# A change to a kernel

A Trainium2 kernel in Tile. Each change is traced through the code before it is run; then its result is given, and at the end why.

## The inputs

From the reference program:

~~~python
D_MODEL = 1024
BATCH = 1
SEQ = 1024
DEPTH = 1
ROPE_THETA = 10000.0
RMS_EPS = 1e-6
NEG_INF = -1e30
MLA_HEADS = 8
MLA_Q_RANK = 256
MLA_KV_RANK = 128
MLA_NOPE_DIM = 64
MLA_ROPE_DIM = 32
MLA_V_DIM = 64
MLA_QK_DIM = MLA_NOPE_DIM + MLA_ROPE_DIM
MLA_WIDTH = MLA_HEADS * MLA_V_DIM
Q_BLOCK = 128
DIL_CONFIGS = ((128, 1), (512, 4), (2048, 16))
DIL_GROUPS = len(DIL_CONFIGS)
DIL_HEADS_PER_GROUP = 8
DIL_HEAD_DIM = 64
DIL_HEADS = DIL_GROUPS * DIL_HEADS_PER_GROUP
DIL_QKV_WIDTH = DIL_HEADS * DIL_HEAD_DIM
DIL_WIDTH = DIL_HEADS_PER_GROUP * DIL_HEAD_DIM
IN_SPLITS = (MLA_Q_RANK, MLA_KV_RANK, MLA_ROPE_DIM, MLA_WIDTH,
             DIL_QKV_WIDTH, DIL_QKV_WIDTH, DIL_QKV_WIDTH, DIL_WIDTH,
             D_MODEL, D_MODEL)
IN_WIDTH = sum(IN_SPLITS)
kernel_name = "hybrid_mla_dilated_gated_encoder"
_drawn_inputs = setup_inputs
def setup_inputs(seed: int = 0) -> dict:
    key = jax.random.key(seed)
    ks = jax.random.split(key, 14)
    f32 = jnp.float32
    def normal(k, shape, fan_in):
        return jax.random.normal(k, shape, f32) * fan_in ** -0.5
    def gain(k, shape):
        return 1.0 + 0.02 * jax.random.normal(k, shape, f32)
    x = jax.random.normal(ks[0], (BATCH, SEQ, D_MODEL), f32)
    positions = jnp.broadcast_to(jnp.arange(SEQ, dtype=jnp.int32)[None, :], (BATCH, SEQ))
    return {
        "x": x,
        "positions": positions,
        "attn_norm_g": gain(ks[1], (DEPTH, D_MODEL)),
        "w_in": normal(ks[2], (DEPTH, D_MODEL, IN_WIDTH), D_MODEL),
        "b_gate": 0.02 * jax.random.normal(ks[3], (DEPTH, 2 * D_MODEL), f32),
        "mla_q_norm_g": gain(ks[4], (DEPTH, MLA_Q_RANK)),
        "mla_kv_norm_g": gain(ks[5], (DEPTH, MLA_KV_RANK)),
        "w_uq": normal(ks[6], (DEPTH, MLA_Q_RANK, MLA_HEADS * MLA_QK_DIM), MLA_Q_RANK),
        "w_ukv": normal(ks[7], (DEPTH, MLA_KV_RANK, MLA_HEADS * (MLA_NOPE_DIM + MLA_V_DIM)), MLA_KV_RANK),
        "w_o_mla": normal(ks[8], (DEPTH, MLA_WIDTH, D_MODEL), MLA_WIDTH),
        "w_o_dil": normal(ks[9], (DEPTH, DIL_WIDTH, D_MODEL), DIL_WIDTH),
        "w_out": normal(ks[10], (DEPTH, D_MODEL, D_MODEL), D_MODEL),
        "final_norm_g": gain(ks[11], (D_MODEL,)),
    }
def setup_inputs(seed=0):
    import zlib
    import numpy as np
    out = dict(_drawn_inputs(seed))
    spreads = {}
    factors = {'attn_norm_g': 8.0,
     'b_gate': 21.74,
     'mla_q_norm_g': 8.0,
     'mla_kv_norm_g': 8.0,
     'final_norm_g': 8.012}
    for name, (base, spread) in spreads.items():
        noise = np.random.default_rng([zlib.crc32(name.encode()), seed]).standard_normal(out[name].shape)
        drawn = base * np.exp(spread * noise) if base else spread * noise
        out[name] = __import__('jax').numpy.asarray(drawn.astype(out[name].dtype))
    for name, factor in factors.items():
        out[name] = (out[name] * factor).astype(out[name].dtype)
    return out
~~~

## The kernel

This version passes the check below. Parts that the changes do not touch are left out, as marked.

~~~python
from contextlib import ExitStack
import numpy as np
import concourse.bacc as bacc
import concourse.bass as bass
import concourse.tile as tile
from concourse import mybir
from concourse.bass_utils import run_bass_kernel_spmd
F32 = mybir.dt.float32
F32R = mybir.dt.float32r
I32 = mybir.dt.int32
AF = mybir.ActivationFunctionType
ALU = mybir.AluOpType
AX = mybir.AxisListType
PSUM = bass.MemoryType.PSUM
DRAM = bass.MemoryType.DRAM
S = 1024
D = 1024
EPS = 1e-6
NEG = -8e30
MAGIC = 12582912.0
INV_2PI = 0.15915493667125702
C_2PI = (6.28125, 0.0019350051879882812, 3.019915981956753e-07, 2.5579538487363607e-12)
PI_LO = 3.1415925
# ... lines 24 to 37 stand in the diff
            next(gen)
        except StopIteration as e:
            return e.value
class Net:
    def __init__(self, tc, a):
        self.tc, self.nc, self.a = tc, tc.nc, a
        self.owed = 0.0
    def feed(self, n):
        self.owed += n
        while self.owed >= 1:
            self.owed -= 1
            if self.manual:
                next(self.fill, None)
                continue
            with self.tc.issue_after(self.anchor.ins):
                next(self.fill, None)
    def dma(self, out, in_):
        out, in_ = (x.bitcast(F32) if x.dtype == F32R else x for x in (out, in_))
        self.nc.sync.dma_start(out=out, in_=in_)
    def mm3(self, out, lh, ll, rh, rl, start, stop, skip=False):
        mm = self.nc.tensor.matmul
        mm(out, lh, rh, start=start, stop=False, skip_group_check=skip)
        mm(out, lh, rl, start=False, stop=False, skip_group_check=skip)
        return mm(out, ll, rh, start=False, stop=stop, skip_group_check=skip)
    def split(self, raw, h, l, sub):
        self.nc.scalar.copy(out=h, in_=raw)
        sub.tensor_tensor(out=l, in0=raw, in1=h.bitcast(F32), op=ALU.subtract)
    def wload(self, src):
        raw = self.wp.tile([128, 8, 128], F32, name="w_raw")
        self.dma(raw, src)
        return raw
    def wtile(self, src, wp=None, n=8, bufs=4, raw=None):
        if raw is None:
            raw = self.wp.tile([128, 8, 128], F32, name="w_raw")
            self.dma(raw[:, :n], src)
        wp = wp or self.wp
        w = []
        for k in range(0, n, 4):
            m = min(4, n - k)
            h = wp.tile([128, 4, 128], F32R, name="w_h", bufs=bufs)
            l = wp.tile([128, 4, 128], F32R, name="w_l", bufs=bufs)
            self.split(raw[:, k:k + m], h[:, :m], l[:, :m], self.nc.gpsimd)
            w.append((h, l))
        return w
    def at(self, w, i):
        return tuple(x[:, i % 4] for x in w[i // 4])
    def proj_steps(self, w, half, pool):
        ps = pool.tile([128, 512], F32, name="pj")
        t = slice(half * 512, half * 512 + 512)
        for kc in range(8):
            self.mm3(ps, *self.at(w, kc), self.hTh[:, kc, t], self.hTl[:, kc, t], kc == 0, kc == 7)
            if kc < 7:
                yield
        return ps
    def constants(self, cp):
        nc, a = self.nc, self.a
        t = cp.tile([128, 1], F32, name="warm")
        nc.vector.memset(t, 0.0)
# ... lines 96 to 98 left out
        self.ident, self.ga, self.gq, self.hb, self.iv = c[:, 0:128], c[:, 128:136], c[:, 136:139], c[:, 139:155], c[:64, 155:156]
    def rsqrt(self, x, scale, pool, n):
# ... lines 101 to 103 left out
        v.tensor_scalar(out=x, in0=x, scalar1=scale, scalar2=EPS, op0=ALU.mult, op1=ALU.add)
# ... lines 105 to 111 left out
    def rsqrt_half(self, x, pool):
        v = self.nc.vector
        y, u = (pool.tile([128, 1], F32, name=f"rs_{c}") for c in "yu")
        self.nc.scalar.activation(out=y, in_=x, func=AF.Sqrt, scale=2.0)
# ... lines 116 to 127 left out
    def latent_proj(self, lp, wl, xp, pj):
# ... lines 129 to 135 left out
        for half in range(2):
            ps = [pj.tile([128, 512], F32, name="pj") for _ in range(4)]
            todo = []
            for kc in range(8):
# ... lines 140 to 144 left out
                for t in range(4):
                    todo.append((kc, t))
# ... lines 147 to 158 left out
            if half == 0:
                v.tensor_scalar(out=self.hb, in0=self.hb, scalar1=0.5, scalar2=None, op0=ALU.mult)
    def token_factors(self, xp, pp):
# ... lines 162 to 169 left out
        pt = pp.tile([128, 512], F32, name="pj")
# ... lines 171 to 175 left out
        self.dma(self.R, flat.partition_broadcast(128))
# ... lines 177 to 201 left out
    def rope(self, pa, pb, cos, sin, tp):
        nc = self.nc
        v = nc.vector
        m = [tp.tile([128, 512], F32, name=f"rope_m{i}") for i in range(4)]
# ... lines 206 to 226 left out
        for half in range(2):
# ... lines 228 to 253 left out
            m = tp.tile([64, 512], F32, name="rope_m0")
# ... lines 255 to 296 left out
    def dil_v(self, g, quad, tp, pj):
        nc, a = self.nc, self.a
        w = []
        for kk in range(2):
            raw = self.wp.tile([128, 4, 256], F32, name="w_raw")
            self.dma(raw, a["wv"][g * 2 + quad, kk])
            for k in range(0, 4, 2):
# ... lines 304 to 307 left out
                w.append((h, l))
        for t in range(8):
# ... lines 310 to 316 left out
            if g < 2:
# ... lines 318 to 320 left out
                x = slice(quad * 512, quad * 512 + 512)
# ... lines 322 to 326 left out
            else:
                st = tp.tile([128, 4, 64], F32, name="dv_s2")
                nc.scalar.mul(st, pv, f)
                self.dma(self.dv[2][128 * t:128 * t + 128, quad * 256:quad * 256 + 256], st.rearrange("p h d -> p (h d)"))
# ... lines 331 to 336 left out
            y = {}
            for i in range(2):
                for k in range(2):
                    x = y[i, k] = tp.tile([128, 512], F32, name=f"y{i}{k}", bufs=2)
                    c = kc + 4 * k
                    self.dma(x, a["xt"][i, :, c])
                    nc.scalar.mul(x, x, self.ga[:, c:c + 1])
            p.tensor_tensor(out=y[1, 1], in0=y[1, 0], in1=y[1, 1], op=ALU.add)
            p.tensor_tensor(out=y[1, 0], in0=y[0, 0], in1=y[1, 0], op=ALU.subtract)
            p.tensor_tensor(out=y[0, 0], in0=y[1, 1], in1=y[0, 0], op=ALU.subtract)
            p.tensor_tensor(out=y[0, 1], in0=y[0, 1], in1=y[0, 0], op=ALU.subtract)
            for i, x in enumerate((y[1, 1], y[0, 0], y[1, 0], y[0, 1])):
                self.split(x, self.sh[i][:, kc], self.sl[i][:, kc], nc.vector)
    def block_loads(self, n, item):
        raw = [self.raw_pools[n % 2].tile([128, 8, 128], F32, name="w_raw", bufs=2) for _ in range(2)]
        for i in range(2):
            self.dma(raw[i], self.a["wt"][item[0] + i])
        self.blk[n] = {(k, i): raw[i][:, 4 * k:4 * k + 4] for k in range(2) for i in range(2)}
    def block_minus(self, j, items):
        n, k = divmod(j, 7)
        if n < len(items) and k in (2, 3, 4, 6):
            b = self.blk[n]
            out, x, y = {2: ((0, 0), (0, 1), (0, 0)), 3: ((0, 1), (1, 1), (0, 1)), 4: ((0, 0), (1, 1), (0, 0)), 6: ((1, 0), (1, 0), (0, 0))}[k]
            self.nc.gpsimd.tensor_tensor(out=b[out], in0=b[x], in1=b[y], op=ALU.subtract)
    def block_operand(self, j, items):
        n, k = divmod(j, 7)
        if n < len(items):
            wp = (self.wp, self.wpx)[j % 2]
            h = wp.tile([128, 4, 128], F32R, name="w_h", bufs=4)
            l = wp.tile([128, 4, 128], F32R, name="w_l", bufs=4)
            self.split(self.blk[n][((0, 0), (1, 0), (0, 0), (0, 1), (0, 0), (1, 1), (1, 0))[k]], h, l, self.nc.gpsimd)
            self.opd[j] = h, l
    def block_product(self, j, ps):
        k = j % 7
        hx = lambda i, c: tuple(x[:, 4 * c:4 * c + 4, 512 * i:512 * i + 512] for x in (self.hTh, self.hTl))
        act = (lambda: hx(0, 0), lambda: hx(0, 1), lambda: self.s[0], lambda: self.s[2], lambda: self.s[1], lambda: self.s[3], lambda: hx(1, 1))[k]()
        w = self.opd.pop(j)
        out = ps["abcdacd"[k]]
        for kc in range(4):
            self.mm3(out, w[0][:, kc], w[1][:, kc], act[0][:, kc], act[1][:, kc], k < 4 and kc == 0, k in (1, 4, 5, 6) and kc == 3, skip=True)
    def block_steps(self, n, item, ps, tp):
        nc = self.nc
        v, act = nc.vector, nc.scalar
        a, b, c, d = (ps[x] for x in "abcd")
        tmp = {}
        def copied(i, x):
            tmp[i] = tp.tile([128, 512], F32, name="st_c", bufs=2)
            act.copy(out=tmp[i], in_=x)
        def both():
            tmp["t"] = tp.tile([128, 512], F32, name="st_t")
            v.tensor_tensor(out=tmp["t"], in0=d, in1=tmp[1], op=ALU.add)
        add = lambda x, i: v.tensor_tensor(out=x, in0=x, in1=tmp[i], op=ALU.add)
        steps = {
            2: [lambda: copied(0, a)],
            3: [lambda: add(b, 0)],
            4: [lambda: copied(1, c)],
            5: [both],
            6: [lambda: copied(2, a), lambda: add(a, "t")],
# ... lines 395 to 400 stand in the diff
        off = 64 if (g == 0 and which) else 0
        st = {}
        def tiles(half):
            for i in range(2):
                if g < 2:
                    st[i, half] = tp.tile([128, 2, 512], F32R, name=f"dq_st{i}{half}")
                else:
                    st[i, half] = st[i, 0] if half else tp.tile([128, S], F32, name=f"dq_st{i}0")
        def rope(half, pa, pb):
            c512 = slice(half * 512, half * 512 + 512)
            cos, sin = self.cos_d[:, c512], self.sin_d[:, c512]
            m = []
            def sines():
                for i, x in enumerate((pb, pa)):
                    m.append(tp.tile([128, 512], F32, name=f"rope_m{i}"))
                    v.tensor_tensor(out=m[i], in0=x, in1=sin, op=ALU.mult)
            def cosines():
                for x in (pa, pb):
                    v.tensor_tensor(out=x, in0=x, in1=cos, op=ALU.mult)
            def sums():
                v.tensor_tensor(out=pa, in0=pa, in1=m[0], op=ALU.subtract)
                v.tensor_tensor(out=pb, in0=pb, in1=m[1], op=ALU.add)
            return sines, cosines, sums
        def views(half, i, x):
            if g == 0:
                return x, [st[i, half][:, p] for p in range(2)]
            if g == 1:
                return x.rearrange("p (m r) -> p r m", r=4), [st[i, half][:, p].rearrange("p (r m) -> p r m", r=4) for p in range(2)]
            return x.rearrange("p (m b e) -> p e b m", b=8, e=2), [st[i, half].rearrange("p (e b m) -> p e b m", e=2, b=8)[:, :, :, 32 * half:32 * half + 32]]
        def high(half, o):
            tiles(half)
            for i in range(2):
                x, y = views(half, i, o[i])
                for e in ((slice(None),) if g < 2 else (0, 1)):
                    ix = (slice(None), e) if g == 2 else slice(None)
                    act.copy(out=y[0][ix], in_=x[ix])
        def low(half, o):
            if g < 2:
                for i in range(2):
                    x, y = views(half, i, o[i])
                    v.tensor_tensor(out=y[1], in0=x, in1=y[0].bitcast(F32), op=ALU.subtract)
        def store(half):
            for i in range(2):
                for j in range(4):
                    x = slice(32 * j, 32 * j + 32)
                    if g < 2:
# ... lines 447 to 453 stand in the diff
        put(8, r0[2])
        put(9, r1[0])
        put(10, lambda: high(0, (b, c)))
        put(10, r1[1])
        put(11, r1[2])
        put(11, lambda: low(0, (b, c)))
        put(12, lambda: high(1, (d, a)))
        put(12, lambda: store(0))
        put(12, lambda: low(1, (d, a)))
        put(13, lambda: store(1))
        return steps
    def blocks(self, items, tp, pp):
        self.blk, self.opd = {}, {}
        self.raw_pools = (self.wp, tp)
        self.s = [(h, l) for h, l in zip(self.sh, self.sl)]
        places = 7 * len(items)
        steps, ps = {}, {}
        for n in range(2):
            self.block_loads(n, items[n])
        for j in range(LEAD):
            self.block_minus(j, items)
            self.block_operand(j, items)
        self.block_minus(LEAD, items)
        with self.tc.manual_schedule():
            for x in range(1, places + 14):
                n, k = divmod(x - 1, 7)
                j = x - 1
                if j < places:
                    if k == 0:
                        ps[n] = {c: pp.tile([128, 512], F32, name=f"st_{c}{n % 2}") for c in "abcd"}
                        steps[n] = self.block_steps(n, items[n], ps[n], tp)
                    self.block_product(j, ps[n])
                todo = []
                for m, y in ((n, k + 1), (n - 1, k + 8)):
                    if m in steps:
                        todo += steps[m].pop(y, [])
                for f in todo:
                    f()
                self.block_operand(j + LEAD, items)
                self.block_minus(j + LEAD + 1, items)
                if j == places - 9:
                    self.raw = [self.wload(self.a["wt"][T_ZM + i]) for i in ZG[:2]]
                if j == places - 3:
                    self.ahead = self.wtile(None, raw=self.raw.pop(0))
                if k == 2 and n + 2 < len(items):
                    self.block_loads(n + 2, items[n + 2])
    def piece(self, src, j, half, zj, br, x, z):
        c = slice(half * 512, half * 512 + 512)
        self.dma(x, src[j][:, c])
        self.dma(z, self.zs[zj][:, c])
        self.nc.vector.tensor_tensor(out=x, in0=x, in1=z, op=ALU.mult)
        self.split(x, br[0][:, j, c], br[1][:, j, c], self.nc.gpsimd)
    def fillers(self):
        nc, tc, a = self.nc, self.tc, self.a
        todo = [(j, half) for j in range(4) for half in range(2)]
        with tc.tile_pool(name="zt", reuse_waits="tile", bufs=2, side="right") as tp:
            z_tile = lambda: tp.tile([128, 512], F32, name="zg_z")
            t_tile = lambda: tp.tile([128, 512], F32, name="zg_t")
            tiles = ZG
            src = lambda n: a["wt"][T_ZM + tiles[n]]
            raw, ahead = self.raw, self.ahead
            def after(i, half, ps):
                z, t = z_tile(), t_tile()
                c = slice(half * 512, half * 512 + 512)
                yield nc.vector.tensor_tensor(out=z, in0=ps, in1=self.R[:, c], op=ALU.mult)
                if i < 8:
                    yield nc.scalar.activation(out=t, in_=z, func=AF.Tanh, scale=0.5)
# ... lines 521 to 523 left out
                else:
                    yield nc.scalar.activation(out=t, in_=z, func=AF.Tanh, scale=0.5, bias=self.hb[:, i - 8:i - 7])
                    yield self.dma(self.gt[i - 8][:, c], t)
            self.tail = None
            for n, i in enumerate(tiles):
                w = ahead
                for half in range(2):
                    ps = self.pj.tile([128, 512], F32, name="pj")
                    t = slice(half * 512, half * 512 + 512)
                    for kc in range(8):
                        self.mm3(ps, *self.at(w, kc), self.hTh[:, kc, t], self.hTl[:, kc, t], kc == 0, kc == 7)
                        if half == 0 and kc == 0 and n + 2 < len(tiles):
                            raw.append(self.wload(src(n + 2)))
# ... lines 537 to 564 left out
        t_tile = lambda: self.ot.tile([128, 512], F32, name="gate")
# ... lines 566 to 574 left out
                if todo and todo[0][0] < self.mla_done:
                    j, h2 = todo.pop(0)
                    self.piece(self.ma, j, h2, j, self.brm, x_tile(), t_tile())
                yield
        while todo:
            while todo[0][0] >= self.mla_done:
                yield
            j, h2 = todo.pop(0)
            self.piece(self.ma, j, h2, j, self.brm, x_tile(), t_tile())
        for dt in range(8):
            if dt % 2 == 0:
                w = self.wtile(a["wom"][dt // 2], n=6)
            for half in range(2):
                c = slice(512 * half, 512 * half + 512)
                t, ps = yield from self.o_proj(0, dt, half, w, dt % 2 * 3, range(3), self.brm, t_tile(), self.pj)
                nc.vector.scalar_tensor_tensor(out=t, in0=t, scalar=1.0, in1=ps, op0=ALU.add, op1=ALU.mult)
                nc.gpsimd.tensor_tensor(out=m1[dt, half], in0=t, in1=m1[dt, half], op=ALU.add)
                self.early.append((half, dt))
                yield
                if self.stop:
                    return
    def o_proj(self, i, dt, half, w, w0, js, br, t, pp, w3=None):
        c = slice(512 * half, 512 * half + 512)
        ps = pp.tile([128, 512], F32, name="pj")
        self.dma(t, self.gt[8 * i + dt][:, c])
        for j in js:
            wh, wl = self.at(w3, dt) if j == 3 and w3 else self.at(w, w0 + j)
            self.mm3(ps, wh, wl, br[0][:, j, c], br[1][:, j, c], j == js[0], j == js[-1])
            if j < js[-1]:
                yield
        return t, ps
    def mla_attention(self, ap, pp):
        nc = self.nc
        v = nc.vector
        for pair in range(4):
            num = [self.bp.tile([128, 512], F32, name=f"num{i}") for i in range(2)]
            nm = ap.tile([128, 2, 8], F32, name="m_nm", bufs=2)
            den = ap.tile([128, 2, 8], F32, name="m_den", bufs=2)
            for hh in range(2):
                h = pair * 2 + hh
                q = self.op.tile([96, 2, S], F32R, name="op_a", bufs=2)
                k = self.op.tile([96, 2, S], F32R, name="op_b", bufs=2)
                vv = self.op.tile([128, 8, 128], F32R, name="op_c", bufs=2)
                self.dma(q[0:64], self.qn[64 * h:64 * h + 64])
                for c in range(2):
                    self.dma(q[64 + 16 * c:80 + 16 * c], self.qr[c][16 * h:16 * h + 16])
                self.dma(k[0:64], self.kn[64 * h:64 * h + 64])
                self.dma(k[64:96], self.kp)
                self.dma(vv, self.mv.rearrange("(c p) x -> p c x", p=128)[:, :, 128 * h:128 * h + 128])
                for u in range(4):
                    if u % 2 == 0:
                        av = self.avp.tile([128, 512], F32, name="av2")
                    P = []
                    for b2 in range(2):
                        qb = u * 2 + b2
                        qs = slice(128 * qb, 128 * qb + 128)
                        s = self.sp2.tile([128, S], F32, name="s_mla")
                        for kb in range(2):
# ... lines 633 to 639 stand in the diff
                    if hh and u % 2:
                        r = self.mla_factors(pair, u // 2, den, ap, pp)
                    a_out = av[:, 256 * (u % 2):256 * (u % 2) + 256]
                    for cp in range(4):
                        pt = pp.tile([128, 512], F32, name="pt", bufs=NB_PT)
                        for c2 in range(2):
                            for b2 in range(2):
# ... lines 647 to 653 stand in the diff
                        for c2 in range(2):
                            kc = cp * 2 + c2
                            s = slice(c2 * 256, c2 * 256 + 256)
                            nc.tensor.matmul(a_out, vv[:, kc], ph[:, s], start=kc == 0, stop=False)
                            nc.tensor.matmul(a_out, vv[:, kc], pl[:, s], start=False, stop=kc == 7)
                    if u % 2 == 1:
                        self.av_sum(av, num[u // 2][64 * hh:64 * hh + 64], ap)
                        if hh:
                            if pair == 3:
                                while self.brm is None:
                                    next(self.fill)
                            self.mla_finish(pair, u // 2, num, r, ap)
            self.mla_done = pair + 1
    def mla_factors(self, pair, half, den, ap, pp):
        nc = self.nc
        v = nc.vector
        d = ap.tile([128, 2, 4], F32, name="m_d", bufs=2)
        v.tensor_scalar(out=d, in0=den[:, :, 4 * half:4 * half + 4], scalar1=2.0, scalar2=None, op0=ALU.mult)
        v.reciprocal(out=d, in_=d)
        tp = pp.tile([128, 512], F32, name="pt", bufs=NB_PT)
        nc.tensor.transpose(tp[:8, :128], d.rearrange("p h b -> p (h b)"), self.ident)
        ds = ap.tile([128, 512], F32, name="av_t", bufs=2)[:8, :128]
        nc.scalar.copy(out=ds, in_=tp[:8, :128])
        self.dma(self.mr[pair, half].rearrange("h (b t) -> (h b) t", t=128), ds)
        r = ap.tile([128, 512], F32, name="bc", bufs=NB_BC)
        for hh in range(2):
            self.dma(r[64 * hh:64 * hh + 64], self.mr[pair, half, hh].partition_broadcast(64))
        return r
    def mla_finish(self, pair, half, num, r, ap):
        nc = self.nc
        c = slice(512 * half, 512 * half + 512)
        x = num[half]
        if pair < 3:
            nc.gpsimd.tensor_tensor(out=x, in0=x, in1=r, op=ALU.mult)
            self.dma(self.ma[pair][:, c], x)
            return
        z = ap.tile([128, 512], F32, name="bc", bufs=NB_BC)
        self.dma(z, self.zs[3][:, c])
        nc.gpsimd.tensor_tensor(out=z, in0=z, in1=r, op=ALU.mult)
        nc.vector.tensor_tensor(out=x, in0=x, in1=z, op=ALU.mult)
        self.split(x, self.brm[0][:, 3, c], self.brm[1][:, 3, c], nc.vector)
    def av_sum(self, av, out, ap, view=None):
        nc = self.nc
        t = ap.tile([128, 512], F32, name="av_t", bufs=2)[:64]
        nc.scalar.copy(out=t, in_=av[64:128])
        i0, i1 = av[0:64], t
        if view is not None:
            i0, i1 = view(i0), view(i1)
        nc.vector.tensor_tensor(out=out, in0=i0, in1=i1, op=ALU.add)
    def soft_block(self, s, mask, p, st, g, hh, b):
        nc = self.nc
        nm, den = st[:, g, 0, hh, b:b + 1], st[:, g, 1, hh, b:b + 1]
        nc.vector.tensor_tensor_reduce(out=p, in0=s, in1=mask, op0=ALU.add, op1=ALU.min, scale=-0.125, scalar=3e38, accum_out=nm)
        nc.scalar.activation(out=p, in_=p, func=AF.Exp, scale=-1.0, bias=nm, accum_out=den)
    def dil_head(self, pair, g, hh, st, nums, ap, dx, pp):
        nc = self.nc
        mm = nc.tensor.matmul
        h = 2 * pair + hh
# ... lines 712 to 725 left out
        def unit(u):
# ... lines 727 to 741 left out
            def maxima():
                p = x["p"] = dx.tile([128, 512], F32, name="p", bufs=3)
                for i in range(2):
# ... lines 745 to 747 left out
                    nc.vector.tensor_tensor_reduce(out=p[:, c], in0=x["s"][:, c], in1=mask, op0=ALU.add, op1=ALU.min, scale=-0.125, scalar=3e38, accum_out=st["st"][:, g, 0, hh, b:b + 1])
            def exponentials():
                for i in range(2):
# ... lines 751 to 753 left out
                    nc.scalar.activation(out=p, in_=p, func=AF.Exp, scale=-1.0, bias=nm, accum_out=den)
            def transposes():
                pt = pp.tile([128, 512], F32, name="pt", bufs=NB_PT)
# ... lines 757 to 805 left out
    def dil_classes(self, pair, st, nums, ap, dx, pp):
# ... lines 807 to 810 left out
        def load_qk():
            q = o["q"] = self.op.tile([128, 2, 8, 2, 64], F32, name="op_b", bufs=2)
            k = o["k"] = self.op.tile([128, 2, 8, 64], F32, name="op_a", bufs=2)
            for hh in range(2):
                h = 2 * pair + hh
# ... lines 816 to 820 left out
        def load_v():
            vz = o["v"] = self.op.tile([128, 16, 2, 64], F32, name="op_c", bufs=2)
            for hh in range(2):
                r, c = slice(64 * hh, 64 * hh + 64), slice(128 * pair + 64 * hh, 128 * pair + 64 * hh + 64)
                nc.gpsimd.memset(vz[r, :, 1 - hh], 0.0)
                self.dma(vz[r, :, hh], self.dv[2].rearrange("(j u) x -> j u x", u=16)[:, :, c])
        def unit(u):
# ... lines 828 to 842 left out
            def exponentials():
                nc.scalar.activation(out=x["p"], in_=x["p"], func=AF.Exp, scale=0.125)
            def transposes():
                pt = pp.tile([128, 512], F32, name="pt", bufs=NB_PT)
# ... lines 847 to 868 left out
    def dil_attention(self, ap, dx, pp):
        items, units, ends = [], [], {}
        for pair in range(4):
            st, nums = {}, {}
            for g in range(2):
                for hh in range(2):
                    items.append(self.dil_head(pair, g, hh, st, nums, ap, dx, pp))
            items.append(self.dil_classes(pair, st, nums, ap, dx, pp))
            ends[len(items) - 1] = self.combine(pair, st, nums, ap, dx, pp)
        for n, it in enumerate(items):
            for k, x in enumerate(it[2]):
                units.append((*x, n if k == len(it[2]) - 1 else None))
# ... lines 881 to 890 left out
        for t in range(-2, N + 11):
# ... lines 892 to 900 left out
            self.feed(DIL_FEED[g])
# ... lines 902 to 904 left out
            self.feed(DIL_FEED[g])
            do(t - 1, 5)
            if 1 <= t <= N:
                last = units[t - 1][-1]
                if last is not None:
                    if last + 2 < len(items):
                        items[last + 2][1]()
                    for k, f in ends.get(last, {}).items():
                        later.setdefault(t + 1 + k, []).append(f)
            for f in later.pop(t, []):
                f()
    def combine(self, pair, st, nums, ap, dx, pp):
# ... lines 917 to 929 left out
        def statistics():
            tp = pp.tile([128, 512], F32, name="pt", bufs=NB_PT)
# ... lines 932 to 934 left out
            self.dma(self.sd[pair].rearrange("g a h (b t) -> (g a h b) t", t=128), ts)
        def by_token():
            sn = o["sn"] = dx.tile([16, 3, 4, 64], F32, name="c_sn", bufs=1)
            for g in range(3):
                n = DIL[g]
                src = self.sd[pair, g].rearrange("a h t -> (a h t)")
# ... lines 941 to 958 left out
        def quotients():
# ... lines 960 to 964 left out
            self.dma(self.rr[pair].rearrange("y (x t) -> x y t", t=64), w[:, 0:3].rearrange("p g h t -> p (g h) t"))
        def spread(half, gs):
            c = slice(512 * half, 512 * half + 512)
            for g in gs:
                r = o[g, half] = ap.tile([128, 512], F32, name="bc", bufs=NB_BC)
                for h in range(2):
                    self.dma(r[64 * h:64 * h + 64], self.rr[pair, 2 * g + h, c].partition_broadcast(64))
        def weighted(half, gs):
# ... lines 973 to 977 left out
            if half and 2 in gs:
                self.dma(self.da[pair], nums[0])
# ... lines 980 to 982 left out
    def output(self, pp):
        nc, a, tc = self.nc, self.a, self.tc
        v = nc.vector
        with tc.tile_pool(name="w3", reuse_waits="tile", bufs=1) as w3p, tc.tile_pool(name="mg", reuse_waits="tile", bufs=1) as mp, tc.tile_pool(name="wo", reuse_waits="tile", bufs=1) as wp:
# ... lines 987 to 989 left out
            gates = [mp.tile([128, 512], F32, name="gate", bufs=5) for _ in range(5)]
# ... lines 991 to 1010 left out
            for n, (half, dt) in enumerate(order):
                c = slice(512 * half, 512 * half + 512)
                t = gates.pop() if gates else mp.tile([128, 512], F32, name="gate", bufs=5)
                if not early(half, dt):
                    if dt // 2 not in w:
                        w[dt // 2] = self.wtile(a["wom"][dt // 2], n=6)
                    t, ps = run_all(self.o_proj(0, dt, half, w[dt // 2], dt % 2 * 3, range(4), self.brm, t, pp, w3))
                else:
                    t, ps = run_all(self.o_proj(0, dt, half, None, 0, [3], self.brm, t, pp, w3))
# ... lines 1020 to 1026 left out
            with tc.tile_pool(name="fin", reuse_waits="tile", bufs=2) as tp:
# ... lines 1028 to 1034 left out
                def part(t, x, ss, i, lo, hi):
                    cs, ts = slice(lo, hi), slice(128 * t, 128 * t + 128)
                    oh, ol = (y[:, :, lo % 512:(hi - 1) % 512 + 1] for y in wo[lo // 512])
                    ps = pp.tile([128, 512], F32, name="pj")[:, :hi - lo]
# ... lines 1039 to 1063 left out
    def run(self):
        tc, nc = self.tc, self.nc
        with ExitStack() as ctx:
            dp = ctx.enter_context(tc.tile_pool(name="dram", bufs=1, space=DRAM))
            dt = lambda name, shape, d=F32: dp.tile(list(shape), d, name=name)
            self.qn, self.kn = dt("s_qn", (512, 2, S), F32R), dt("s_kn", (512, 2, S), F32R)
            self.qr, self.kp = dt("s_qr", (2, 128, 2, S), F32R), dt("s_kp", (32, 2, S), F32R)
            self.mv = dt("s_mv", (S, 1024), F32R)
            self.dq = [dt(f"s_dq{g}", (8, 2, 32, 2 if g < 2 else 1, S), F32R if g < 2 else F32) for g in range(3)]
            self.dk = [dt(f"s_dk{g}", (8, 2, 32, 2 if g < 2 else 1, S + (128 if g == 0 else 0)), F32R if g < 2 else F32) for g in range(3)]
            self.dv = [dt("s_dv0", (S + 128, 1024), F32R), dt("s_dv1", (S, 1024), F32R), dt("s_dv2", (S, 512))]
            self.zs, self.gt = dt("s_zs", (8, 128, S)), dt("s_gt", (16, 128, S))
            self.ma, self.da = dt("s_ma", (4, 128, S)), dt("s_da", (4, 128, S))
            self.mr, self.sd, self.rr = dt("s_mr", (4, 2, 2, 512)), dt("s_sd", (4, 3, 2, 2, S)), dt("s_rr", (4, 6, S))
            cp = ctx.enter_context(tc.tile_pool(name="const", reuse_waits="tile", bufs=1))
            self.constants(cp)
            self.rs, self.cst = dt("s_rs", (8, 128)), dt("s_cs", (64, 2, S))
            self.rcol = cp.tile([128, 8], F32, name="rcol")
            self.ht_pool = ExitStack()
            self.end_pools = ExitStack()
            self.brm_pool = ExitStack()
            self.wp = ctx.enter_context(tc.tile_pool(name="wp", reuse_waits="tile", bufs=2, side="right"))
            hp = self.ht_pool.enter_context(tc.tile_pool(name="ht", reuse_waits="tile", bufs=1, side="right"))
            self.R = hp.tile([128, S], F32, name="R")
            self.hTh = hp.tile([128, 8, S], F32R, name="hT_h")
            self.hTl = hp.tile([128, 8, S], F32R, name="hT_l")
            with tc.tile_pool(name="wpx", reuse_waits="tile", bufs=2, side="right") as self.wpx, tc.tile_pool(name="cosd", reuse_waits="tile", bufs=1, side="right") as dpool, ExitStack() as sums:
                with tc.tile_pool(name="pj_a", reuse_waits="tile", bufs=NB_A, space=PSUM) as pj, tc.tile_pool(name="dvp", reuse_waits="tile", bufs=3, side="right") as vp:
                    with tc.tile_pool(name="lp", reuse_waits="tile", bufs=1) as lp, tc.tile_pool(name="pj_l", reuse_waits="tile", bufs=8 - NB_A, space=PSUM) as pl:
                        with tc.tile_pool(name="wl", reuse_waits="tile", bufs=1) as wl, tc.tile_pool(name="xp", reuse_waits="tile", bufs=3) as xp:
                            self.latent_proj(lp, wl, xp, pj)
                            self.tables(xp)
                            self.token_factors(xp, pl)
                            m = cp.tile([128, 896], F32, name="masks")
                            for x, y, n in ((0, 1024, 256), (256, 896, 128), (384, 256, 512)):
                                self.dma(m[:, x:x + n], self.a["masks"][:, y:y + n])
                            self.mask0 = m[:, 64:320], m[:, 384:640], m[:, 640:896]
                            self.mask1 = m[:, 128:384], m[:, 0:256]
                        with tc.tile_pool(name="cosm", reuse_waits="tile", bufs=1) as mpool, tc.tile_pool(name="up", reuse_waits="tile", bufs=1) as lp:
                            self.cos_m, self.sin_m = self.table(mpool, "cs_m", 32)
                            self.cos_d, self.sin_d = self.table(dpool, "cs_d", 0)
                            up = self.up_weights(lp)
                            with tc.tile_pool(name="lt", reuse_waits="tile", bufs=2) as tp:
                                self.latents(up, lp, tp, pl)
                            self.dil_v(0, 0, vp, pj)
                            self.dil_v(0, 1, vp, pj)
                    sp = sums.enter_context(tc.tile_pool(name="sums", reuse_waits="tile", bufs=1))
                    with tc.tile_pool(name="bs", reuse_waits="tile", bufs=1) as tp:
                        self.block_sums(sp, tp)
                        self.dil_v(1, 0, vp, pj)
                    for g, quad in ((1, 1), (2, 0), (2, 1)):
                        self.dil_v(g, quad, vp, pj)
                    for x in (self.cos_d, self.sin_d):
                        for half in range(2):
                            c = slice(512 * half, 512 * half + 512)
                            nc.gpsimd.tensor_tensor(out=x[:, c], in0=x[:, c], in1=self.R[:, c], op=ALU.mult)
                    z = vp.tile([128, 8, 64], F32, name="zero", bufs=1)
                    nc.gpsimd.memset(z, 0.0)
                    for r in (0, S + 64):
                        self.dma(self.dv[0][r:r + 64].rearrange("r (a b) -> (r a) b", b=512), z.rearrange("p a b -> p (a b)"))
# ... lines 1124 to 1130 stand in the diff
            self.manual, self.whole = True, False
            self.fill = self.fillers()
            with tc.tile_pool(name="op", reuse_waits="tile", bufs=1) as self.op, tc.tile_pool(name="ap", reuse_waits="tile", bufs=1) as ap:
                with tc.tile_pool(name="dx", reuse_waits="tile", bufs=1) as dx, tc.tile_pool(name="pj_b", reuse_waits="tile", bufs=2, space=PSUM) as self.pj, \
                        tc.tile_pool(name="at_s", reuse_waits="tile", bufs=1, space=PSUM) as self.sp, tc.tile_pool(name="av_b", reuse_waits="tile", bufs=2, space=PSUM) as self.avp:
                    self.pt0 = [dx.tile([128, 19 * 128], F32R, name=f"pt0_{c}") for c in "hl"]
                    for x in self.pt0:
                        nc.gpsimd.memset(x.bitcast(F32).rearrange("p (s q) -> p s q", q=128)[:, 0:19:9], 0.0)
                    with tc.manual_schedule():
                        self.dil_attention(ap, dx, pp)
                        while not self.whole:
                            next(self.fill)
                        run_all(self.tail)
                        self.manual, self.tail = False, None
                self.pj = at.enter_context(tc.tile_pool(name="pj_c", reuse_waits="tile", bufs=1, space=PSUM))
                self.avp = at.enter_context(tc.tile_pool(name="av_c", reuse_waits="tile", bufs=NB_AV, space=PSUM))
                with tc.tile_pool(name="brd", reuse_waits="tile", bufs=1) as self.bp, tc.tile_pool(name="at_s2", reuse_waits="tile", bufs=2, space=PSUM) as self.sp2:
                    self.p_first = [self.bp.tile([128, S], F32, name="p", bufs=3)]
                    self.brd = [self.bp.tile([128, 4, S], F32R, name=f"brd_{c}") for c in "hl"]
                    self.dil_done = True
                    self.mla_attention(ap, pp)
                    self.stop = True
                    for _ in self.fill:
                        pass
            at.close()
            with tc.tile_pool(name="yo", reuse_waits="tile", bufs=5, space=PSUM) as py:
                self.output(py)
            self.end_pools.close()
def _layout(inputs):
    f = np.ascontiguousarray
    w = np.asarray(inputs["w_in"])[0].reshape(8, 128, 8096)
    ar = np.arange
    def cols(c):
        return f(w[:, :, c].transpose(1, 0, 2))
    tiles = [416 + 128 * i + ar(128) for i in range(4)]
    tiles += [5536 + 128 * i + ar(128) for i in range(4)]
    tiles += [6048 + 128 * i + ar(128) for i in range(16)]
    for g in range(3):
        for quad in range(2):
            for base in (928, 2464):
                for c in range(2):
                    tiles.append(np.concatenate([base + (g * 8 + quad * 4 + j) * 64 + c * 32 + ar(32) for j in range(4)]))
    wv = np.stack([cols(4000 + i * 256 + ar(256)).reshape(128, 2, 4, 256).transpose(1, 0, 2, 3) for i in range(6)])
    uq = np.asarray(inputs["w_uq"])[0].reshape(2, 128, 8, 96).transpose(1, 0, 2, 3)
    uq = np.concatenate([uq[..., s].reshape(128, 2, -1) for s in (slice(0, 64), slice(64, 80), slice(80, 96))], axis=2)
    ukv = np.asarray(inputs["w_ukv"])[0].reshape(128, 8, 2, 64).transpose(0, 2, 1, 3).reshape(128, 1024)
    wo = [np.asarray(inputs[n])[0].reshape(4, 128, 4, 2, 128).transpose(2, 1, 3, 0, 4) for n in ("w_o_mla", "w_o_dil")]
    i32 = np.float32(10000.0) ** (-ar(0, 64, 2, dtype=np.float32) / np.float32(64))
    i16 = np.float32(10000.0) ** (-ar(0, 32, 2, dtype=np.float32) / np.float32(32))
    q, c = ar(128)[:, None], ar(256)[None, :]
    band = (c >= q) & (c <= q + 128)
    m0 = np.stack([band, band & (c >= 64), band & (c < 192)], 1)
    m1 = np.stack([np.abs(q + 128 * b - c) <= 64 for b in range(2)], 1)
    mask = lambda m: f(np.where(m, np.float32(0), np.float32(NEG)).astype(np.float32))
    consts = np.zeros((128, 156), np.float32)
    consts[:, 0:128] = np.eye(128, dtype=np.float32)
    consts[:, 128:136] = np.asarray(inputs["attn_norm_g"])[0].reshape(8, 128).T
    consts[:, 136:138] = np.asarray(inputs["mla_q_norm_g"])[0].reshape(2, 128).T
# ... lines 1189 to 1219 left out
~~~

## The check

Each version is built for the chip and then run in the instruction-level simulator with its race detector on. The run must end, and the outputs must be finite and agree with the reference within bounds. A version can fail by a data race, a semaphore race, a deadlock, NaN or inf, wrong values, a read of memory that it has not written, or a refusal by the build. The simulator fills memory that was never written with NaN and refuses most reads of bytes that still belong to an earlier tile. Tile gives a tile its slot at its first write; tiles of one tag take their slots in the order in which the code first writes them, while other ready work may be reordered; a deadlock over slots is found when the kernel is built. The race detector takes semaphore waits and drains, with what follows from them, as order. Queue order serves between TensorE's matmuls and transposes, except in the row-tile case below; on another engine it does not order a compute instruction's write after an earlier compute instruction's read, whatever the distance. It also counts as data races, when nothing orders them, two engines on one PSUM bank and 32-partition quadrant, reads included; two matmuls from different row tiles of one tiling mode into one bank and quadrant; and two Pool instructions in which different Q7 cores both read or both write the same 16 partitions, the cores being counted from each operand's start partition. A wait on an engine's compute instruction covers its earlier compute instructions. Most reads of SBUF or PSUM bytes last written under another tensor's name are refused, padding included.

## Change 1, to the kernel above

~~~diff
--- before.py
+++ after.py
@@ -24,14 +24,15 @@
 QK_SCALE = float(np.float32(96.0 ** -0.5))
 FIRST_FEED = 19
 DIL_FEED = (1.43, 1.43, 2.5, 2)
-FEED = (0.95, 0.95)
+FEED = (0.58, 0.58, 0.58, 1.05)
 NB_BC = 5
 NB_A = 6
 NB_S, NB_PT, NB_AV = 2, 2, 1
 DIL = (1, 4, 16)
 T_ZM, T_QK = 0, 24
 LEAD = 5
-ZG = (4, 5, 6, 7, 0, 1, 2, 3, *range(16, 24), *range(8, 16))
+ZG = (4, 5, 6, 7, 0, 1, 2, 3, *range(16, 24))
+BLOCK_GATES = (8, 10, 12, 14)
 def run_all(gen):
     while True:
         try:
@@ -395,6 +396,26 @@
             7: [lambda: add(c, 2)],
             9: [lambda: add(d, 2)],
         }
+        put = lambda k, f: steps.setdefault(k, []).append(f)
+        if len(item) == 1:
+            def gate(i, half, x):
+                c = slice(512 * half, 512 * half + 512)
+                z = tp.tile([128, 512], F32, name=f"rope_m{i}")
+                t = tp.tile([128, 512], F32, name=f"dq_st{i}{half}")
+                j = item[0] - T_ZM - 8 + i
+                def times():
+                    v.tensor_tensor(out=z, in0=x, in1=self.R[:, c], op=ALU.mult)
+                def tanh():
+                    act.activation(out=t, in_=z, func=AF.Tanh, scale=0.5, bias=self.hb[:, j:j + 1])
+                    self.dma(self.gt[j][:, c], t)
+                return times, tanh
+            for k, i, half, x in ((4, 0, 0, b), (7, 1, 1, a), (8, 1, 0, c), (10, 0, 1, d)):
+                def both_steps(k=k, i=i, half=half, x=x):
+                    times, tanh = gate(i, half, x)
+                    times()
+                    tanh()
+                put(k, both_steps)
+            return steps
         _, g, quad, which = item
         parts = 2 if g < 2 else 1
         dst = (self.dq if which == 0 else self.dk)[g][4 * quad:4 * quad + 4]
@@ -447,7 +468,6 @@
                         self.dma(dst[j, i, :, :, off + 512 * half:off + 512 * half + 512], st[i, half][x])
                     elif half:
                         self.dma(dst[j, i, :, 0], st[i, 0][x])
-        put = lambda k, f: steps.setdefault(k, []).append(f)
         r0, r1 = rope(0, b, c), rope(1, d, a)
         put(7, r0[0])
         put(8, r0[1])
@@ -633,7 +653,7 @@
                             ks = slice(512 * kb, 512 * kb + 512)
                             self.anchor = self.mm3(s[:, ks], q[:, 0, qs], q[:, 1, qs], k[:, 0, ks], k[:, 1, ks], True, True)
                         v.tensor_reduce(out=nm[:, hh, qb:qb + 1], in_=s, axis=AX.X, op=ALU.max, negate=True)
-                        self.feed(FEED[0])
+                        self.feed(FEED[pair])
                         p = self.p_first.pop() if self.p_first else self.bp.tile([128, S], F32, name="p", bufs=3)
                         nc.scalar.activation(out=p, in_=s, func=AF.Exp, bias=nm[:, hh, qb:qb + 1], accum_out=den[:, hh, qb:qb + 1])
                         P.append(p)
@@ -647,7 +667,7 @@
                                 kc = cp * 2 + c2
                                 o = c2 * 256 + b2 * 128
                                 self.anchor = nc.tensor.transpose(pt[:, o:o + 128], P[b2][:, 128 * kc:128 * kc + 128], self.ident)
-                        self.feed(FEED[1])
+                        self.feed(FEED[pair])
                         ph = ap.tile([128, 512], F32R, name="pt_h", bufs=2)
                         pl = ap.tile([128, 512], F32R, name="pt_l", bufs=2)
                         self.split(pt, ph, pl, v)
@@ -1124,7 +1144,7 @@
                         for p in range(2):
                             self.dma(self.dk[0][:, :, :, p, r:r + 64].rearrange("h c x t -> (c x) h t"), z[:64])
                 with tc.tile_pool(name="dt", reuse_waits="tile", bufs=1, side="right") as tp, tc.tile_pool(name="st", reuse_waits="tile", bufs=1, space=PSUM) as pp:
-                    self.blocks([(T_QK + (g * 2 + quad) * 4 + which * 2, g, quad, which) for quad in range(2) for g in range(3) for which in range(2)], tp, pp)
+                    self.blocks([(T_QK + (g * 2 + quad) * 4 + which * 2, g, quad, which) for quad in range(2) for g in range(3) for which in range(2)] + [(T_ZM + i,) for i in BLOCK_GATES], tp, pp)
             at = ExitStack()
             pp = ctx.enter_context(tc.tile_pool(name="at", reuse_waits="tile", bufs=1, space=PSUM))
             self.dil_done, self.mla_done, self.brm, self.early, self.stop = False, 0, None, [], False
~~~

### Trace

1. The diff, in order.
   - `FEED` grows from two entries to four.
   - `ZG` loses `range(8, 16)`, and `BLOCK_GATES = (8, 10, 12, 14)` is new.
   - `block_steps` gains a branch for one-element items. It puts `gate` steps at 4, 7, 8 and 10, uses pool tags `rope_m{i}` and `dq_st{i}{half}`, reads PSUM `b, a, c, d`, `self.R` and `self.hb`, and writes `self.gt[j]`. The `put` line moves up.
   - Both feeds in `mla_attention` index `FEED[pair]`.
   - `blocks` receives four more items, 12 to 15.

2. `FEED`. `for pair in range(4)` indexes four entries, so nothing is out of range. The rate changes only how many filler steps go between attention steps. The fillers left over are drained by `while not self.whole`, `while self.brm is None` and `for _ in self.fill`. This closes as far as the printed lines show.

3. Which gate tiles move? The old filler wrote `self.gt[i - 8]` with `bias=self.hb[:, i - 8:i - 7]` for i in 8..15. The new `j = item[0] - T_ZM - 8 + i` gives 0, 1 for item (8,) and 6, 7 for item (14,), so it covers gt 0..7 once each. `block_loads` fetches `wt[item[0] + i]`, which is tiles 8..15. The remaining `ZG` covers 4..7, 0..3 and 16..23. Every tile is made exactly once, and `hb` has 16 columns. Coverage holds.

4. Are a, b, c, d final, and the right quarters, when the gates read them? Products go to `"abcdacd"[k]`, and step y follows product k = y-1.
   - b: product 1, then `add(b, 0)` at step 3. The gate is at step 4.
   - a: product 4, then `add(a, "t")` at step 6. The gate is at 7.
   - c: product 5, then `add(c, 2)` at 7. The gate is at 8.
   - d: product 6, then `add(d, 2)` at 9. The gate is at 10.

   The rope path uses `rope(0, b, c)` and `rope(1, d, a)`, so half 0 is b (i=0) and c (i=1), and half 1 is d and a. The gate tuples (0,0,b), (1,1,a), (1,0,c), (0,1,d) agree. Values are sound.

5. Operand legality. `v.tensor_tensor(out=z, in0=x, in1=self.R[:, c])` has one PSUM input and one SBUF input, both starting at partition 0. The Trainium skill allows VectorE only one tensor input from PSUM, and this keeps to it. The activation reads SBUF with a `[128,1]` bias. The DMA goes from SBUF to DRAM. `self.R` lies in the `ht` pool, which was filled before `blocks`; `hb` was halved in `latent_proj`. All legal.

6. PSUM reuse. Names `st_{c}{n%2}` fill eight banks with one slot each. The last gate read of item n is at place x = 7n+10, and item n+2 first writes at x = 7n+15. So the reads are issued before the tiles are wanted again. The last item, 15, has its final step at x = 115, inside `range(1, places + 14)` with places = 112. This closes.

7. SBUF tags: who holds `rope_m0` when item 12 asks for it? The pool `dt` is opened with `bufs=1`, and the gate's `tp.tile([128, 512], F32, name=f"rope_m{i}")` names no bufs, so the tag has one slot. Item 11 is the last of the rope list: quad 1, g = 2, which = 1. Its places by hand:
   - y=7 is x=84: `r0[0]` writes the first rope_m0.
   - y=9 is x=86: `put(9, r1[0])` runs `sines`, which writes the second rope_m0.
   - y=11 is x=88: `put(11, r1[2])` runs `sums`, which reads `m[0]`, that second rope_m0.

   Item 12 reaches y=4 at x = 84+4 = 88, the same place. Its step 4 is `(4, 0, 0, b)`, whose `times()` writes a new rope_m0.

8. Which comes first within place 88? The loop is `for m, y in ((n, k + 1), (n - 1, k + 8))`. At x=88, divmod(87, 7) = (12, 3), so the pair is (12, 4) and then (11, 11). `todo` therefore holds item 12's steps before item 11's. The gate's multiply is traced before `sums` of item 11. The new rope_m0 needs the slot of the old one, and the old one's last reader is a later VectorE instruction.

   Could that reader move ahead? The whole loop stands in `with self.tc.manual_schedule():`, so the written order is the queue order, and VectorE is a strict FIFO by the Trainium skill. The multiply waits for a release that only the subtract behind it can give. That is a cycle.

9. Does an ordinary item meet this too? A rope item n+1 first writes rope_m0 at its own y=7, which is x = 7n+14, after item n's `sums` at 7n+11. So places 1 to 84 have no such inversion; the first gate, with its early step 4, creates it.

10. The other tag, `dq_st00`. For g = 2, `st[i, half] = st[i, 0] if half`, so one tile serves both halves.
    - x=87 (y=10): `high(0, ...)` writes it.
    - x=89 (y=12): `high(1, ...)` writes it again on ScalarE.
    - x=90 (y=13): `store(1)` sends it out by DMA.

    Item 12's `tanh` at x=88 writes a new `dq_st00`, also a single slot. It would wait for a DMA at x=90, while the ScalarE copy at x=89 sits behind it. This is a second cycle of the same kind, independent of the first.

11. Later gates. Item 12's own y=7, x=91, uses rope_m1 and `dq_st11`. Item 11 last read rope_m1 at x=88, and its g = 2 path has no `dq_st11`. Between gate items, item 13's step 4 (x=95) asks for rope_m0 and dq_st00, while item 12's y=10 (x=94) has already issued its use of rope_m0 and dq_st01. Those places have no inversion, so only the change from rope to gate items is at fault.

12. Weighing. The indices, values, PSUM banks and operands all agree with the rope and filler code. What fails is single-slot reuse at place 88: the first gate requests rope_m0 before item 11's last read of it is issued, and dq_st00 two places before its store. Under the manual order neither slot can be freed, on any run, and a deadlock over slots is found at the build. No race or wrong value can be met before that. The remaining doubt is only whether the manual schedule would let later work pass. The expected outcome is a deadlock.

Verdict before the run: it deadlocks (chance of passing: 4 in 100).

### Result

The version deadlocked.

~~~text
DeadlockException: Deadlock detected!
Tile rope_m0_4844 (needed by I-4846, InstTensorTensor from kernel.py::407) is waiting for a slot of tag 'rope_m0' (without tag= or offset=, a tile's tag is its name) of pool 'dt' (bufs=1); all of that tag's slots are held by rope_m0_4793.
If the tiles on a line above must be live at the same time, raise bufs= for their tag or give some of them another tag.
  line 1238, in kernel: r = run_bass_kernel_spmd(program(arrays), [arrays], core_ids=[0])
  line 1233, in program: with tile.TileContext(nc, schedule_with_timeline_sim=True) as tc:
~~~

## Trying a fix

Steps 7, 8 and 10 found it: rope_m0_4844 is item 12's tile at place 88, rope_m0_4793 item 11's, in the single slot of 'dt'. A repair must put the `b` gate past place 90; step 7 does, and needs no added SBUF.

~~~diff
--- before.py
+++ after.py
@@ -410,5 +410,5 @@
                     self.dma(self.gt[j][:, c], t)
                 return times, tanh
-            for k, i, half, x in ((4, 0, 0, b), (7, 1, 1, a), (8, 1, 0, c), (10, 0, 1, d)):
+            for k, i, half, x in ((7, 0, 0, b), (7, 1, 1, a), (8, 1, 0, c), (10, 0, 1, d)):
                 def both_steps(k=k, i=i, half=half, x=x):
                     times, tanh = gate(i, half, x)
~~~

Item 12's first gate moves to place 91, after `sums` at 88 and `store(1)` at 90, so both `rope_m0` and `dq_st00` have all earlier uses issued. PSUM `b` stays untouched until item n+2 at place 7n+16, well after 7n+7. No tile or byte is added. What remains is a fault the build hid, likely in the left-out filler lines, which now run without tiles 8 to 15. Chance of passing: 86 in 100.

The patched version passed the check.

The run confirms that with the first gate at step 7 the build finds no deadlock and the check passes; it was not run on a chip. It does not test `dq_st00` alone. The patch cures the fault. It gives up reading `b` three places earlier. "A repair must put the `b` gate past place 90" is too strong: tags of the gate's own for `z` and `t` would also part it from item 11's slots, at the cost of more SBUF; that was not run. The fault feared in left-out lines was a guess, and none showed.

## Why change 1 failed

The deciding rule is that tiles of one tag share its `bufs` slots, as the message says, and under `self.tc.manual_schedule()` a request cannot be overtaken by the read that would free its slot when that read is written later on the same engine. In the passing kernel a following rope item first wrote the tag at its own step 7, three places after `sums`, which protected the same lines.

On a chip. The build stops while the instructions are being ordered, so no program exists and nothing reaches a chip.

The trace in hindsight. Steps 7 and 8 hold and decided it. The result settles the doubt left in step 12, whether the manual schedule would let later work pass: the build did not. Step 10's second cycle, on `dq_st00`, was not reported, and no run shows it alone. The patched version has neither cycle, its first gate standing at x=91, after the store at x=90. Step 2 rests partly on left-out lines for `self.whole`; it limits itself to the printed lines.

To carry over. When a new kind of item joins a software pipeline that is issued in manual order, compare the place at which it first writes each shared tag with the place of the last use of the tile whose slot it needs, and within one place check which item's steps are issued first.
